# A change to a kernel

A Trainium2 kernel in Tile for eight cores. Each change is traced through the code before it is run; then its result is given, and at the end why.

## The inputs

From the reference program:

~~~python
D_MODEL = 1024
BATCH = 1
SEQ = 256
DEPTH = 2
HG_HEADS = 8
HG_DK = 128
HG_DV = 128
HG_WIDTH = HG_HEADS * HG_DK
HG_CHUNK = 64
ATT_Q_HEADS = 16
ATT_KV_HEADS = 4
ATT_GROUP = ATT_Q_HEADS // ATT_KV_HEADS
ATT_HEAD_DIM = 64
ATT_WIDTH = ATT_Q_HEADS * ATT_HEAD_DIM
ATT_KV_WIDTH = ATT_KV_HEADS * ATT_HEAD_DIM
WINDOW = 128
ATT_BLOCK = 128
ROPE_THETA = 500000.0
ROPE_DIM = ATT_HEAD_DIM // 4
FFN_HIDDEN = ((8 * D_MODEL // 3 + 255) // 256) * 256
EPS = 1e-6
MIN_F = 1e-30
IN_SIZES = (HG_WIDTH, HG_WIDTH, HG_WIDTH, HG_WIDTH, ATT_WIDTH, ATT_KV_WIDTH, ATT_KV_WIDTH, D_MODEL, D_MODEL)
IN_COLS = 4 * HG_WIDTH + ATT_WIDTH + 2 * ATT_KV_WIDTH + 2 * D_MODEL
kernel_name = "hgrn2_swa_sink_gated_hybrid"
_drawn_inputs = setup_float32
def setup_float32(seed: int = 0) -> dict:
    key = jax.random.key(0)
    ks = jax.random.split(key, 16)
    f32 = jnp.float32
    nrm = lambda k, shape, scale: jax.random.normal(k, shape, f32) * scale
    return {
        "x": nrm(ks[0], (BATCH, SEQ, D_MODEL), 1.0),
        "norm1": 1.0 + nrm(ks[1], (DEPTH, D_MODEL), 0.01),
        "w_in": nrm(ks[2], (DEPTH, D_MODEL, IN_COLS), D_MODEL ** -0.5),
        "lb_logits": nrm(ks[3], (DEPTH, HG_WIDTH), 0.5),
        "hg_norm": 1.0 + nrm(ks[4], (DEPTH, HG_WIDTH), 0.01),
        "attn_sinks": nrm(ks[5], (DEPTH, ATT_Q_HEADS), 0.5),
        "w_pa": nrm(ks[6], (DEPTH, HG_WIDTH, D_MODEL), HG_WIDTH ** -0.5),
        "w_pb": nrm(ks[7], (DEPTH, ATT_WIDTH, D_MODEL), ATT_WIDTH ** -0.5),
        "w_o": nrm(ks[8], (DEPTH, D_MODEL, D_MODEL), D_MODEL ** -0.5),
        "norm2": 1.0 + nrm(ks[9], (DEPTH, D_MODEL), 0.01),
        "w_gate": nrm(ks[10], (DEPTH, D_MODEL, FFN_HIDDEN), D_MODEL ** -0.5),
        "w_up": nrm(ks[11], (DEPTH, D_MODEL, FFN_HIDDEN), D_MODEL ** -0.5),
        "w_down": nrm(ks[12], (DEPTH, FFN_HIDDEN, D_MODEL), FFN_HIDDEN ** -0.5),
        "final_norm": 1.0 + nrm(ks[13], (D_MODEL,), 0.01),
    }
def setup_float32(seed=0):
    import zlib
    import numpy as np
    out = dict(_drawn_inputs(seed))
    spreads = {}
    factors = {'norm1': 7.145,
     'lb_logits': 3.563,
     'hg_norm': 8.0,
     'attn_sinks': 6.415,
     'norm2': 5.518,
     'final_norm': 5.487}
    for name, (base, spread) in spreads.items():
        noise = np.random.default_rng([zlib.crc32(name.encode()), seed]).standard_normal(out[name].shape)
        drawn = base * np.exp(spread * noise) if base else spread * noise
        out[name] = __import__('jax').numpy.asarray(drawn.astype(out[name].dtype))
    for name, factor in factors.items():
        out[name] = (out[name] * factor).astype(out[name].dtype)
    return out
def setup_inputs():
    return {k: jnp.asarray(v).astype(jnp.bfloat16) for k, v in setup_float32(0).items()}
~~~

## The kernel

This version passes the check below. Lines that stand in the diff are not repeated here, as marked.

~~~python
import math
import numpy as np
import ml_dtypes
from concourse import mybir
import concourse.bass as bass
ALU = mybir.AluOpType
ACT = mybir.ActivationFunctionType
AX = mybir.AxisListType
BF = mybir.dt.bfloat16
F32 = mybir.dt.float32
GROUP = [list(range(8))]
LN2 = math.log(2.0)
EPS = 1e-6
ZMIN = -69.07755279
PAT = "R p f -> S p R f"
def input_shard_spec():
# ... lines 17 to 23 stand in the diff
def bf(a):
    return np.ascontiguousarray(a).astype(ml_dtypes.bfloat16)
def const_tables():
    u = np.arange(128)[:, None]
    t = np.arange(128)[None, :]
    M = np.zeros((128, 9, 128), np.float32)
    mask = np.zeros((128, 8, 128), np.float32)
    M[:, 0, :] = u > t
    M[:, 8, :] = u <= t
    for i, h in enumerate((64, 32, 16, 8, 4, 2, 1)):
        mid = (t // (2 * h)) * 2 * h + h
        M[:, 1 + i, :] = np.where(t >= mid, (u >= mid) & (u <= t), (u > t) & (u < mid))
# ... lines 36 to 45 stand in the diff
        ang = (np.arange(128) + 128 * h)[:, None].astype(np.float32) * inv[None, :].astype(np.float32)
        c, s = np.cos(ang), np.sin(ang)
        tabs += [c, c, -s, s]
    rope = np.concatenate(tabs, 1).astype(np.float32)
    return bf(cb), rope
def kernel(tc, ins, outs):
    nc = tc.nc
    V, S, T, G = nc.vector, nc.scalar, nc.tensor, nc.gpsimd
    out = outs[0]
    cb_np, rope_np = const_tables()
# ... lines 56 to 124 stand in the diff
        V.memset(kc[:, 2:3], EPS)
        V.memset(kc[:, 3:4], 0.0)
        b40, bm40, beps = kc[:, 0:1], kc[:, 1:2], kc[:, 2:3]
        ones = P.tile([128, 128], BF, name="ones")
        V.memset(ones[:], 1.0)
        pm = P.tile([2, 128], BF, name="pm")
        V.memset(pm[0:2, :], -1.0)
        V.memset(pm[0:1, :], 1.0)
        gps = bank(BF, 1024)
        T.transpose(gps[:, 0:8], gat[0:8, :], ident[0:8, 0:8])
        g1c = P.tile([128, 8], F32, name="g1c")
        V.tensor_copy(out=g1c[:], in_=gps[:, 0:8])
        gps2 = bank(BF, 1024)
        T.transpose(gps2[:, 0:5], gat2[0:5, :], ident[0:5, 0:5])
        gv = P.tile([128, 5], F32, name="gv")
        V.tensor_copy(out=gv[:, 0:5], in_=gps2[:, 0:5])
        def rbuf(nm, shp, dt=BF):
            return P.tile(shp, dt, name=nm)
        X = {}
        for l in range(2):
            for h in range(2):
                if l:
                    X["x", l, h] = rbuf(f"Xx{l}{h}", [128, 8, 128])
                    X["xs", l, h] = rbuf(f"Xxs{l}{h}", [128, 8, 1], F32)
# ... lines 149 to 155 stand in the diff
        keys = list(X.keys())
        late = {}
        def late_consts():
            lbp = bank()
            T.matmul(lbp[:, 0:128], lhsT=pm[:], rhs=lbr[:], start=True, stop=True)
            T.matmul(lbp[:, 128:132], lhsT=ones[0:1, :], rhs=skr[:], start=True, stop=True)
            T.matmul(lbp[:, 256:384], lhsT=ones[0:1, :], rhs=fnr[:], start=True, stop=True)
            d = W.tile([128, 128], F32, name="lbd")
            V.tensor_scalar(d[:], lbp[:, 0:128], -ZMIN, None, ALU.min)
            lb = P.tile([128, 128], F32, name="lb")
            omlb = P.tile([128, 128], F32, name="omlb")
            le = W.tile([128, 128], F32, name="lbe")
            S.activation(le[:], d[:], ACT.Exp)
            ll = W.tile([128, 128], F32, name="lbl")
            S.activation(ll[:], le[:], ACT.Ln, bias=b40, scale=2.0 ** -40)
            S.activation(lb[:], ll[:], ACT.Exp, bias=bm40, scale=-1.0)
            V.tensor_tensor(omlb[:], le[:], lb[:], ALU.mult)
            sink = P.tile([128, 2, 2], F32, name="sink")
            V.tensor_copy(out=sink[:], in_=lbp[:, 128:132].rearrange("p (a b) -> p a b", a=2))
            nsink = P.tile([128, 2, 2], F32, name="nsink")
            V.tensor_scalar(nsink[:], sink[:], -1.0, None, ALU.mult)
            fn = P.tile([128, 128], F32, name="fn")
            V.tensor_copy(out=fn[:], in_=lbp[:, 256:384])
            late.update(lb=lb, omlb=omlb, sink=sink, nsink=nsink, fn=fn)
        st = [dict(), dict()]
        vpad = [[P.tile([128, 192], BF, name=f"vpad{l}{h}") for h in range(2)] for l in range(2)]
        for l in range(2):
            for h in range(2):
                G.memset(vpad[l][h][:], 0.0)
        with tc.collective(replica_groups=GROUP, shared_outs=[X[k][:] for k in keys if not (k[0] in ('oh', 'oa', 'mx', 'x1', 'hd') and k[1])], sems=len(keys)) as cc:
# ... lines 186 to 193 stand in the diff
                lnv = W.tile([128, 1], F32, name="ln" + tag, bufs=4)
                S.activation(lnv[:], ssq, ACT.Ln, bias=beps, scale=1.0 / 1024)
                S.activation(r[:], lnv[:], ACT.Exp, scale=-0.5)
                return r
            def rstd_from(k):
                s = W.tile([128, 1], F32, name="ssq8", bufs=4)
                V.tensor_reduce(s[:], X[k][:].rearrange("p r o -> p (r o)"), AX.X, ALU.add)
                return rstd_of(s[:], "x")
            def init(h):
                s = st[h]
                junk = W.tile([128, 1024], BF, name="junk", tag="E")
                ssq = W.tile([128, 1], F32, name="ssq0")
                S.activation(junk[:], xtok[h][:], ACT.Square, accum_out=ssq[:])
# ... lines 207 to 213 stand in the diff
                s["xT"] = xT
            def own_x(h):
                tp = bank(BF, 1024)
                T.transpose(tp[:, 0:128], xo[:, h, :], ident)
# ... lines 218 to 284 stand in the diff
                kb = qkT[:, 1, :].unsqueeze(1)
                if h == 0:
                    V.tensor_tensor(KE[:], E[:], kb.to_broadcast([128, 8, 128]), ALU.mult)
                    V.tensor_tensor(QE[:, 1:8], E[:, 1:8], qb.to_broadcast([128, 7, 128]), ALU.mult)
                    s["KE"] = KE
                else:
                    V.tensor_tensor(KE[:, 0:7], E[:, 0:7], kb.to_broadcast([128, 7, 128]), ALU.mult)
# ... lines 292 to 298 stand in the diff
                        if j < 7:
                            T.matmul(sc[:, i * 128:(i + 1) * 128], lhsT=KE[:, lv + j, :], rhs=QE[:, lv + j, :],
                                     start=True, stop=True)
                        else:
                            T.matmul(sc[:, i * 128:(i + 1) * 128], lhsT=qkT[:, 1, :], rhs=qkT[:, 0, :],
                                     start=True, stop=True)
                    V.tensor_tensor(Sm[:, 4 * b:4 * b + 4, :], sc[:].rearrange("p (l t) -> p l t", l=4),
                                    msk[:, 4 * b:4 * b + 4, :], ALU.mult)
                if h == 1:
                    scx = bank()
                    T.matmul(scx[:, 0:128], lhsT=st[0]["KE"][:, 0, :], rhs=QE[:, 7, :], start=True, stop=True)
# ... lines 310 to 326 stand in the diff
                ol = W.tile([128, 1], F32, name="ol")
                orr = W.tile([128, 1], F32, name="orr")
                S.activation(ol[:], osq[:], ACT.Ln, bias=beps, scale=1.0 / 128)
# ... lines 330 to 356 stand in the diff
                for i in range(2):
                    for b in range(h + 1):
# ... lines 359 to 364 stand in the diff
                es = W.tile([128, 2], F32, name="es")
                ls = W.tile([128, 2], F32, name="ls")
# ... lines 367 to 388 stand in the diff
                    for b in range(h + 1):
                        T.matmul(oa[:, 0:128], lhsT=vpad[l][b][:, 64 * (1 - i):64 * (1 - i) + 128],
                                 rhs=pT[:, i * nk + b * 128:i * nk + (b + 1) * 128],
                                 start=n == 0, stop=n == 2 * (h + 1) - 1)
                        n += 1
# ... lines 394 to 406 stand in the diff
                    for k in range(8):
                        T.matmul(y[:, i * 128:(i + 1) * 128], lhsT=w[l][:, k, :], rhs=X[nm_, l, h][:, k, :],
                                 start=k == 0, stop=k == 7)
                m1 = W.tile([128, 2, 128], F32, name="m1")
                V.tensor_tensor(m1[:], y[:, 0:256].rearrange("p (a c) -> p a c", a=2), gT[:], ALU.mult)
# ... lines 412 to 419 stand in the diff
                    T.matmul(po[:, 0:128], lhsT=wo[l][:, k, :], rhs=X["mx", l, h][:, k, :], start=k == 0, stop=k == 7)
                def resid(psum, old, g, kx, ks, tag):
                    x1 = W.tile([128, 128], F32, name="xr" + tag, bufs=3)
                    V.tensor_tensor(x1[:], psum, old, ALU.add)
                    xg = W.tile([128, 128], BF, name="xg" + tag)
                    V.tensor_scalar(xg[:], x1[:], g, None, ALU.mult)
                    bcast(kx, xg[:])
                    sq = W.tile([128, 128], BF, name="sq" + tag)
                    S.activation(sq[:], x1[:], ACT.Square)
                    ps = bank()
                    T.matmul(ps[:, 0:1], lhsT=sq[:], rhs=ones[:, 0:1], start=True, stop=True)
                    sp = W.tile([128, 1], F32, name="sp" + tag)
                    S.copy(sp[:], ps[:, 0:1])
                    bcast(ks, sp[:])
                    return x1
                x1 = resid(po[:, 0:128], s["xres"][:], gv[:, l:l + 1], ("x1", l, h), ("x1s", l, h), "a")
                yield
                pg, pu = bank(), bank()
                for w, p in ((wg, pg), (wu, pu)):
                    for k in range(8):
                        T.matmul(p[:, 0:352], lhsT=X["x1", l, h][:, k, :], rhs=w[l][:, k, :], start=k == 0, stop=k == 7)
# ... lines 441 to 473 stand in the diff
                    jk = W.tile([128, 128], BF, name="jk3")
                    sp = W.tile([128, 1], F32, name="spf")
                    S.activation(jk[:], pd[:, 0:128], ACT.Square, accum_out=sp[:])
                    bcast(("fs", 2, h), sp[:])
                    yield
                    rf = rstd_from(("fs", 2, h))
                    ob = xtok[h]
                    V.tensor_scalar(ob[:], X["f", 2, h][:].rearrange("p r c -> p (r c)"), rf[:], None, ALU.mult)
                    nc.sync.dma_start(out=out[0, h * 128:(h + 1) * 128, :], in_=ob[:])
# ... lines 483 to 496 stand in the diff
~~~

## The check

Each version is built for the chip and then run in the instruction-level simulator with its race detector on. The run must end, and the outputs must be finite and agree with the reference within bounds. A version can fail by a data race, a semaphore race, a deadlock, NaN or inf, wrong values, a read of memory that it has not written, or a refusal by the build. The simulator fills memory that was never written with NaN and refuses most reads of bytes that still belong to an earlier tile. Tile gives a tile its slot at its first write; tiles of one tag take their slots in the order in which the code first writes them, while other ready work may be reordered; a deadlock over slots is found when the kernel is built.

## Change 1, to the kernel above

~~~diff
--- before.py
+++ after.py
@@ -17,7 +17,7 @@
     A = ("core_a", "core_b", "hbm")
     return {
         "w_pa": (None, None, A), "w_pb": (None, None, A), "w_o": (None, None, A),
-        "w_gate": (None, None, A), "w_up": (None, None, A), "w_down": (None, None, A),
+        "w_gate": (None, None, A), "w_up": (None, None, A), "w_down": (None, A, None),
         "lb_logits": (None, A), "hg_norm": (None, A), "attn_sinks": (None, A),
         "norm2": (None, A), "final_norm": (A,),
     }
@@ -36,10 +36,9 @@
         mask[:, i, :] = (u // (2 * h) == t // (2 * h)) & (u % (2 * h) < h) & (t % (2 * h) >= h)
     mask[:, 7, :] = u == t
     NEG = -1e30
-    mbA = np.where(t <= u, 0.0, NEG)
     mbB = np.concatenate([np.where(t > u, 0.0, NEG), np.where(t <= u, 0.0, NEG)], 1)
     cb = np.concatenate([np.eye(128), M.reshape(128, -1), mask.reshape(128, -1),
-                         mbA, mbA, mbB, mbB], 1)
+                         mbB], 1)
     inv = 500000.0 ** (-np.arange(8) * 2.0 / 16)
     tabs = []
     for h in range(2):
@@ -56,69 +55,89 @@
     cb_d = nc.inline_tensor(cb_np)
     rope_d = nc.inline_tensor(rope_np)
     with tc.sbuf_pool(name="sb", bufs=1) as P, tc.sbuf_pool(name="wk", bufs=2) as W, \
-            tc.psum_pool(name="ps", bufs=8) as PP:
+            tc.psum_pool(name="ps", bufs=7) as PP:
         def bank(dt=F32, n=512):
             return PP.tile([128, n], dt, name="bk", tag="bk")
         S.preload_act_table_set("natural_log_exp_and_others")
-        pid = nc.sync.partition_id()
+        EN = {"n": []}
+        def wload(dst, src, depth=None):
+            i = nc.sync.dma_start(out=dst, in_=src)
+            if depth and len(EN["n"]) >= depth:
+                tc.add_manual_dep(i.ins, EN["n"][-depth].ins.name, mybir.DependencyInfo(
+                    mybir.DependencyClass.Sync, mybir.DependencyReason.DATA), reason="pace")
+            EN["n"].append(i)
+            return i
         xtok = [P.tile([128, 1024], BF, name=f"xtok{h}") for h in range(2)]
-        for h in range(2):
-            nc.sync.dma_start(out=xtok[h][:], in_=ins["x"][0, h * 128:(h + 1) * 128, :])
         ncb = cb_np.shape[1]
         cb = P.tile([128, ncb], BF, name="cb")
-        S.dma_start(out=cb[:, 0:128], in_=cb_d[:, 0:128])
         gat = P.tile([32, 128], BF, name="gat")
-        S.dma_start(out=gat[0:8, :], in_=ins["norm1"][0].rearrange("(k p) -> k p", p=128))
         gat2 = P.tile([32, 128], BF, name="gat2")
-        S.dma_start(out=gat2[0:2, :], in_=ins["norm2"][:, :])
-        S.dma_start(out=gat2[2:4, :], in_=ins["hg_norm"][:, :])
         win = [P.tile([128, 8, 1024], BF, name=f"win{l}") for l in range(2)]
-        nc.sync.dma_start(out=gat2[4:5, :], in_=ins["norm1"][1, bass.ds(pid * 128, 128)].unsqueeze(0))
         xo = P.tile([128, 2, 128], BF, name="xo")
         lbr = P.tile([2, 128], BF, name="lbr")
         skr = P.tile([1, 4], BF, name="skr")
         fnr = P.tile([1, 128], BF, name="fnr")
         rope = P.tile([128, 2, 2, 16], F32, name="rope")
-        def win_src(l, off, n, kv=False):
-            base = off + ((pid >> 1) * 64 if kv else pid * 128)
-            return ins["w_in"][l][:, bass.ds(base, n)].rearrange("(k p) c -> p k c", p=128)
-        WCOL = [(1024, 128, 0, 0), (0, 128, 128, 0), (2048, 128, 256, 0), (5120, 64, 384, 1), (5376, 64, 448, 1),
-                (3072, 128, 512, 0), (5632, 128, 640, 0), (6656, 128, 768, 0), (4096, 128, 896, 0)]
-        def load_win(l):
-            for off, n, dst, kv in WCOL:
-                nc.sync.dma_start(out=win[l][:, :, dst:dst + n], in_=win_src(l, off, n, kv))
-        load_win(0)
-        nc.sync.dma_start(out=xo[:], in_=ins["x"][0, :, bass.ds(pid * 128, 128)].rearrange("(h p) c -> p h c", p=128))
-        S.dma_start(out=cb[:, 128:], in_=cb_d[:, 128:])
-        S.dma_start(out=rope[:], in_=rope_d[:, :].rearrange("p (a b c) -> p a b c", a=2, b=2))
-        S.dma_start(out=lbr[:], in_=ins["lb_logits"][:, :])
-        S.dma_start(out=skr[:], in_=ins["attn_sinks"][:, :].rearrange("a b -> (a b)").unsqueeze(0))
-        S.dma_start(out=fnr[:], in_=ins["final_norm"][:].unsqueeze(0))
         wpa, wpb, wo, wg, wu, wd = [], [], [], [], [], []
         for l in range(2):
             for lst, nm in ((wpa, "w_pa"), (wpb, "w_pb"), (wo, "w_o")):
                 lst.append(P.tile([128, 8, 128], BF, name=f"{nm}{l}"))
             for lst, nm in ((wg, "w_gate"), (wu, "w_up")):
                 lst.append(P.tile([128, 8, 352], BF, name=f"{nm}{l}"))
-            wd.append(P.tile([88, 8, 4, 128], BF, name=f"w_d{l}"))
-        def load_rest(l):
+            wd.append(P.tile([88, 4, 1024], BF, name=f"w_d{l}"))
+        WCOL = dict(hf=(1024, 128, 0, 0), hq=(0, 128, 128, 0), hi=(2048, 128, 256, 0), ak=(5120, 64, 384, 1),
+                    av=(5376, 64, 448, 1), hg=(3072, 128, 512, 0), ga=(5632, 128, 640, 0), gb=(6656, 128, 768, 0),
+                    aq=(4096, 128, 896, 0))
+        def load_win(l, names, depth=None):
+            for n_ in names.split():
+                off, n, dst, kv = WCOL[n_]
+                base = off + ((pid >> 1) * 64 if kv else pid * 128)
+                wload(win[l][:, :, dst:dst + n],
+                      ins["w_in"][l][:, bass.ds(base, n)].rearrange("(k p) c -> p k c", p=128), depth)
+        def load_sq(l, names, depth=None):
             for t, nm in ((wpa, "w_pa"), (wpb, "w_pb"), (wo, "w_o")):
-                nc.sync.dma_start(out=t[l][:], in_=ins[nm][l].rearrange("(k p) c -> p k c", p=128))
-            for k in range(0, 8, 4):
-                for t, nm in ((wg, "w_gate"), (wu, "w_up")):
-                    nc.sync.dma_start(out=t[l][:, k:k + 4, :],
-                                      in_=ins[nm][l][k * 128:(k + 4) * 128].rearrange("(k p) c -> p k c", p=128))
-            for r in range(0, 8, 4):
-                nc.sync.dma_start(out=wd[l][:, r:r + 4], in_=ins["w_down"][l][r * 352:(r + 4) * 352].rearrange(
-                    "(r p j) c -> p r j c", p=88, j=4))
-        load_rest(0)
-        load_win(1)
-        load_rest(1)
+                if nm in names.split():
+                    wload(t[l][:], ins[nm][l].rearrange("(k p) c -> p k c", p=128), depth)
+        def load_ffn(l, depth=None):
+            for t, nm in ((wg, "w_gate"), (wu, "w_up")):
+                for k in range(0, 8, 4):
+                    wload(t[l][:, k:k + 4, :],
+                          ins[nm][l][k * 128:(k + 4) * 128].rearrange("(k p) c -> p k c", p=128), depth)
+        def load_wd(l, depth=None):
+            for j in range(0, 4, 2):
+                wload(wd[l][:, j:j + 2], ins["w_down"][l].rearrange("(p j) c -> p j c", j=4)[:, j:j + 2], depth)
+        S.dma_start(out=cb[:, 0:128], in_=cb_d[:, 0:128])
+        S.dma_start(out=gat[0:8, :], in_=ins["norm1"][0].rearrange("(k p) -> k p", p=128))
+        S.dma_start(out=gat2[0:2, :], in_=ins["norm2"][:, :])
+        S.dma_start(out=gat2[2:4, :], in_=ins["hg_norm"][:, :])
+        for h in range(2):
+            nc.sync.dma_start(out=xtok[h][:], in_=ins["x"][0, h * 128:(h + 1) * 128, :])
+        pid = nc.sync.partition_id()
+        load_win(0, "hf hq")
+        wload(cb[:, 128:1280], cb_d[:, 128:1280])
+        load_win(0, "hi ak av")
+        wload(cb[:, 1280:], cb_d[:, 1280:])
+        load_win(0, "hg aq")
+        wload(rope[:], rope_d[:, :].rearrange("p (a b c) -> p a b c", a=2, b=2))
+        wload(skr[:], ins["attn_sinks"][:, :].rearrange("a b -> (a b)").unsqueeze(0))
+        load_win(0, "ga gb", 3)
+        wload(gat2[4:5, :], ins["norm1"][1, bass.ds(pid * 128, 128)].unsqueeze(0), 3)
+        load_sq(0, "w_pa w_pb", 3)
+        wload(xo[:], ins["x"][0, :, bass.ds(pid * 128, 128)].rearrange("(h p) c -> p h c", p=128), 3)
+        load_sq(0, "w_o", 3)
+        wload(lbr[:], ins["lb_logits"][:, :], 3)
+        wload(fnr[:], ins["final_norm"][:].unsqueeze(0), 3)
+        load_ffn(0, 3)
+        load_wd(0, 3)
+        load_win(1, "hf hq hi ak av hg aq ga gb", 3)
+        load_sq(1, "w_pa w_pb w_o", 3)
+        load_ffn(1, 3)
+        load_wd(1, 3)
         ident = cb[:, 0:128]
         Mc = cb[:, 128:128 + 9 * 128].rearrange("p (l t) -> p l t", l=9)
         msk = cb[:, 1280:1280 + 1024].rearrange("p (l t) -> p l t", l=8)
-        mbA = cb[:, 2304:2560]
-        mbB = cb[:, 2560:3072]
+        mbA = cb[:, 2432:2560].unsqueeze(1).to_broadcast([128, 2, 128])
+        mbB = cb[:, 2304:2560].unsqueeze(1).to_broadcast([128, 2, 256])
         kc = P.tile([128, 4], F32, name="kc")
         V.memset(kc[:, 0:1], 2.0 ** -40)
         V.memset(kc[:, 1:2], -40 * LN2)
@@ -149,7 +168,7 @@
                 for nm in ("oh", "oa", "mx", "x1"):
                     X[nm, l, h] = X[nm, 0, h] if l else rbuf(f"X{nm}{l}{h}", [128, 8, 128])
                 X["x1s", l, h] = rbuf(f"Xx1s{l}{h}", [128, 8, 1], F32)
-                X["hd", l, h] = X["hd", 0, h] if l else rbuf(f"Xhd{l}{h}", [88, 8, 4, 128])
+                X["hd", l, h] = X["hd", 0, h] if l else rbuf(f"Xhd{l}{h}", [128, 8, 128])
         for h in range(2):
             X["f", 2, h] = rbuf(f"Xf{h}", [128, 8, 128])
             X["fs", 2, h] = rbuf(f"Xfs{h}", [128, 8, 1], F32)
@@ -186,8 +205,8 @@
             sem = {k: cc.sems[i] for i, k in enumerate(keys)}
             def bcast(k, src):
                 dst = X[k]
-                d = dst[:].rearrange("p r j t -> p r (j t)") if k[0] == "hd" else dst[:]
-                inc = cc.remote_dma_broadcast_einops(d, src, remote_sem=sem[k], repeat=PAT)
+                kw = dict(rearrange="R p S f -> S p R f") if k[0] == "hd" else dict(repeat=PAT)
+                inc = cc.remote_dma_broadcast_einops(dst[:], src, remote_sem=sem[k], **kw)
                 cc.wait_inc(sem[k], inc, acquire=[dst[:]])
             def rstd_of(ssq, tag):
                 r = W.tile([128, 1], F32, name="r" + tag, bufs=4)
@@ -207,7 +226,7 @@
                 tp = bank(BF, 1024)
                 for k in range(8):
                     T.transpose(tp[:, k * 128:(k + 1) * 128], xtok[h][:, k * 128:(k + 1) * 128], ident)
-                xT = W.tile([128, 8, 128], BF, name="xT0", tag="KE", bufs=3)
+                xT = W.tile([128, 8, 128], BF, name="xT0")
                 V.tensor_tensor(xT[:], tp[:].rearrange("p (k t) -> p k t", k=8),
                                 g1c[:].unsqueeze(2).to_broadcast([128, 8, 128]), ALU.mult)
                 s["r"] = rstd_of(ssq[:], "x")
@@ -218,67 +237,93 @@
                 xres = P.tile([128, 128], F32, name=f"xres0{h}")
                 S.copy(xres[:], tp[:, 0:128])
                 st[h]["xres"] = xres
-            def sig_chain(z, n, tag):
-                e = W.tile([128, n], F32, name="e" + tag, tag="e1" if tag == "1" else "ee")
-                L = e
-                sg = W.tile([128, n], F32, name="sg" + tag) if tag == "1" else e
+            def silu_parts(z, n, tag):
+                e = W.tile([128, n], F32, name="e" + tag, tag="ee")
                 S.activation(e[:], z, ACT.Exp, scale=-1.0)
-                S.activation(L[:], e[:], ACT.Ln, bias=b40, scale=2.0 ** -40)
-                S.activation(sg[:], L[:], ACT.Exp, bias=bm40, scale=-1.0)
-                return L, sg
+                S.activation(e[:], e[:], ACT.Ln, bias=b40, scale=2.0 ** -40)
+                S.activation(e[:], e[:], ACT.Exp, bias=bm40, scale=-1.0)
+                return e
             def layer(h, l):
                 s = st[h]
                 if l == 0:
                     init(h)
+                    yield
                     xT = s["xT"]
                 else:
                     xT = X["x", l, h]
                 pA = bank()
-                for k in range(8):
-                    T.matmul(pA[:], lhsT=xT[:, k, :], rhs=win[l][:, k, 0:512], start=k == 0, stop=k == 7)
-                if l:
+                def proj(p, c0, lo, hi):
+                    for k in range(8):
+                        T.matmul(p[:, lo:hi], lhsT=xT[:, k, :], rhs=win[l][:, k, c0 + lo:c0 + hi],
+                                 start=k == 0, stop=k == 7)
+                if l == 0:
+                    proj(pA, 0, 0, 128)
+                    r = s["r"][:]
+                    yield
+                    proj(pA, 0, 128, 256)
+                else:
+                    proj(pA, 0, 0, 512)
                     s["r"] = rstd_from(("xs", l, h))
-                r = s["r"][:]
-                yield
-                z1 = W.tile([128, 256], F32, name="z1")
-                V.tensor_scalar(z1[:], pA[:, 0:256], r, ZMIN, ALU.mult, ALU.max)
-                L1, sg1 = sig_chain(z1[:], 256, "1")
+                    r = s["r"][:]
+                zf = W.tile([128, 128], F32, name="zf")
+                V.tensor_scalar(zf[:], pA[:, 0:128], r, ZMIN, ALU.mult, ALU.max)
+                ef = W.tile([128, 128], F32, name="ef")
+                S.activation(ef[:], zf[:], ACT.Exp, scale=-1.0)
+                lf1 = W.tile([128, 128], F32, name="lf1")
+                S.activation(lf1[:], ef[:], ACT.Ln, bias=b40, scale=2.0 ** -40)
+                lf = W.tile([128, 128], BF, name="lf")
+                if l == 0:
+                    V.tensor_scalar(lf[:], lf1[:], 40 * LN2, -1.0, ALU.add, ALU.mult)
+                else:
+                    le = W.tile([128, 128], F32, name="le")
+                    V.tensor_tensor(le[:], ef[:], late["lb"][:], ALU.mult)
+                    S.activation(le[:], le[:], ACT.Ln, bias=b40, scale=2.0 ** -40)
+                    V.tensor_tensor(lf[:], le[:], lf1[:], ALU.subtract)
+                yield
+                qkk = W.tile([128, 2, 128], BF, name="qkk")
+                zq = W.tile([128, 128], F32, name="zq")
+                V.tensor_scalar(zq[:], pA[:, 128:256], r, ZMIN, ALU.mult, ALU.max)
+                lo = h
+                E = W.tile([128, 8, 128], BF, name="E")
+                ebs = []
+                for b in range(2):
+                    eb = bank()
+                    T.matmul(eb[:], lhsT=lf[:], rhs=Mc[:, lo + 4 * b:lo + 4 * b + 4, :], start=True, stop=True)
+                    ebs.append(eb)
+                sq_ = silu_parts(zq[:], 128, "q")
+                S.activation(lf1[:], lf1[:], ACT.Exp, bias=bm40, scale=-1.0)
+                if l == 0:
+                    V.tensor_tensor(qkk[:, 1, :], ef[:], lf1[:], ALU.mult)
+                else:
+                    V.tensor_tensor(ef[:], ef[:], late["omlb"][:], ALU.mult)
+                    V.tensor_tensor(qkk[:, 1, :], ef[:], lf1[:], ALU.mult)
+                V.tensor_tensor(qkk[:, 0, :], zq[:], sq_[:], ALU.mult)
+                for b in range(2):
+                    S.activation(E[:, 4 * b:4 * b + 4, :], ebs[b][:].rearrange("p (l t) -> p l t", l=4), ACT.Exp)
+                if l == 0:
+                    proj(pA, 0, 256, 384)
+                    proj(pA, 0, 384, 512)
                 vb = W.tile([128, 128], BF, name="vb", bufs=4)
                 V.tensor_scalar(vb[:], pA[:, 256:384], r, None, ALU.mult)
                 s["vb"] = vb
                 qk = W.tile([128, 3, 64], BF, name="qk")
-                S.activation(qk[:, 2, :], pA[:, 384:448], ACT.Copy, scale=r)
+                V.tensor_scalar(qk[:, 2, :], pA[:, 384:448], r, None, ALU.mult)
                 V.tensor_scalar(vpad[l][h][:, 64:128], pA[:, 448:512], r, None, ALU.mult)
+                yield
+                tq = bank(BF, 1024)
+                qkT = W.tile([128, 2, 128], BF, name="qkT")
+                for i in (1, 0):
+                    T.transpose(tq[:, i * 128:(i + 1) * 128], qkk[:, i, :], ident)
+                V.tensor_copy(out=qkT[:], in_=tq[:, 0:256].rearrange("p (a t) -> p a t", a=2))
                 pB = bank()
-                for k in range(8):
-                    T.matmul(pB[:], lhsT=xT[:, k, :], rhs=win[l][:, k, 512:1024], start=k == 0, stop=k == 7)
-                yield
-                qkk = W.tile([128, 2, 128], BF, name="qkk")
-                lf = W.tile([128, 128], BF, name="lf")
-                if l == 0:
-                    V.tensor_scalar(lf[:], L1[:, 0:128], 40 * LN2, -1.0, ALU.add, ALU.mult)
-                    V.tensor_scalar(qkk[:, 1, :], sg1[:, 0:128], -1.0, 1.0, ALU.mult, ALU.add)
-                else:
-                    f = W.tile([128, 128], F32, name="f")
-                    V.tensor_tensor(f[:], sg1[:, 0:128], late["omlb"][:], ALU.mult)
-                    V.tensor_tensor(f[:], f[:], late["lb"][:], ALU.add)
-                    lnf = W.tile([128, 128], F32, name="lnf")
-                    S.activation(lnf[:], f[:], ACT.Ln, scale=2.0 ** 50)
-                    V.tensor_scalar(lf[:], lnf[:], -50 * LN2, None, ALU.add)
-                    V.tensor_scalar(qkk[:, 1, :], f[:], -1.0, 1.0, ALU.mult, ALU.add)
-                V.tensor_tensor(qkk[:, 0, :], z1[:, 128:256], sg1[:, 128:256], ALU.mult)
-                lo = h
-                E = W.tile([128, 8, 128], BF, name="E")
-                for b in range(2):
-                    eb = bank()
-                    T.matmul(eb[:], lhsT=lf[:], rhs=Mc[:, lo + 4 * b:lo + 4 * b + 4, :], start=True, stop=True)
-                    S.activation(E[:, 4 * b:4 * b + 4, :], eb[:].rearrange("p (l t) -> p l t", l=4), ACT.Exp)
-                tq = bank(BF, 1024)
-                for i in range(2):
-                    T.transpose(tq[:, i * 128:(i + 1) * 128], qkk[:, i, :], ident)
-                qkT = W.tile([128, 2, 128], BF, name="qkT")
-                V.tensor_copy(out=qkT[:], in_=tq[:, 0:256].rearrange("p (a t) -> p a t", a=2))
-                yield
+                if l == 0:
+                    proj(pB, 512, 0, 128)
+                    yield
+                    proj(pB, 512, 384, 512)
+                    yield
+                else:
+                    proj(pB, 512, 0, 512)
+                    yield
                 QE = W.tile([128, 8, 128], BF, name="QE")
                 KE = W.tile([128, 8, 128], BF, name="KE", bufs=3)
                 qb = qkT[:, 0, :].unsqueeze(1)
@@ -292,7 +337,7 @@
                     V.tensor_tensor(QE[:], E[:], qb.to_broadcast([128, 8, 128]), ALU.mult)
                 lv = 1 - h
                 Sm = W.tile([128, 8, 128], BF, name="Sm")
-                for b in range(2):
+                for b in (1, 0):
                     sc = bank()
                     for i in range(4):
                         j = 4 * b + i
@@ -310,17 +355,33 @@
                     SX = W.tile([128, 128], BF, name="SX")
                     S.copy(SX[:], scx[:, 0:128])
                 yield
+                S.activation(qk[:, 0:2, :], pB[:, 384:512].rearrange("p (a b) -> p a b", a=2), ACT.Copy, scale=r)
+                C16 = rope[:, h, 0, :].unsqueeze(1).to_broadcast([128, 3, 16])
+                t1 = W.tile([128, 3, 16], F32, name="t1")
+                t2 = W.tile([128, 3, 16], F32, name="t2")
+                G.tensor_tensor(t1[:], qk[:, :, 0:16], C16, ALU.mult)
+                G.tensor_tensor(t2[:, :, 0:8], qk[:, :, 8:16],
+                                rope[:, h, 1, 0:8].unsqueeze(1).to_broadcast([128, 3, 8]), ALU.mult)
+                G.tensor_tensor(t2[:, :, 8:16], qk[:, :, 0:8],
+                                rope[:, h, 1, 8:16].unsqueeze(1).to_broadcast([128, 3, 8]), ALU.mult)
+                G.tensor_tensor(qk[:, :, 0:16], t1[:], t2[:], ALU.add)
                 o = bank()
-                for j in range(8):
-                    T.matmul(o[:, 0:128], lhsT=Sm[:, j, :], rhs=vb[:], start=j == 0, stop=(j == 7 and h == 0))
+                for j in (4, 5, 6, 7, 0, 1, 2, 3):
+                    T.matmul(o[:, 0:128], lhsT=Sm[:, j, :], rhs=vb[:], start=j == 4, stop=(j == 3 and h == 0))
                 if h == 1:
                     T.matmul(o[:, 0:128], lhsT=SX[:], rhs=st[0]["vb"][:], start=False, stop=True)
+                ta = bank(BF, 1024)
+                for i in range(3):
+                    T.transpose(ta[0:64, i * 128:(i + 1) * 128], qk[:, i, :], ident)
+                if l == 0:
+                    yield
+                    proj(pB, 512, 128, 256)
+                    proj(pB, 512, 256, 384)
                 z2 = W.tile([128, 384], F32, name="z2", tag="zz")
-                V.tensor_scalar(z2[:], pB[:, 0:384], r, ZMIN, ALU.mult, ALU.max)
-                S.activation(qk[:, 0:2, :], pB[:, 384:512].rearrange("p (a b) -> p a b", a=2), ACT.Copy, scale=r)
-                _, sg2 = sig_chain(z2[:], 384, "2")
+                V.tensor_scalar(z2[:, 0:128], pB[:, 0:128], r, ZMIN, ALU.mult, ALU.max)
+                sgg = silu_parts(z2[:, 0:128], 128, "g")
                 slg = W.tile([128, 128], F32, name="slg")
-                V.tensor_tensor(slg[:], z2[:, 0:128], sg2[:, 0:128], ALU.mult)
+                V.tensor_tensor(slg[:], z2[:, 0:128], sgg[:], ALU.mult)
                 jk2 = W.tile([128, 128], BF, name="jk2")
                 osq = W.tile([128, 1], F32, name="osq")
                 S.activation(jk2[:], o[:, 0:128], ACT.Square, accum_out=osq[:])
@@ -330,27 +391,10 @@
                 S.activation(orr[:], ol[:], ACT.Exp, scale=-0.5)
                 og = W.tile([128, 128], BF, name="og")
                 V.scalar_tensor_tensor(og[:], o[:, 0:128], orr[:], slg[:], ALU.mult, ALU.mult)
-                to = bank(BF, 1024)
-                T.transpose(to[:, 0:128], og[:], ident)
-                oh = W.tile([128, 128], BF, name="oh")
-                V.tensor_scalar(oh[:], to[:, 0:128], gv[:, 2 + l:3 + l], None, ALU.mult)
-                bcast(("oh", l, h), oh[:])
-                yield
-                C16 = rope[:, h, 0, :].unsqueeze(1).to_broadcast([128, 3, 16])
-                t1 = W.tile([128, 3, 16], F32, name="t1")
-                t2 = W.tile([128, 3, 16], F32, name="t2")
-                G.tensor_tensor(t1[:], qk[:, :, 0:16], C16, ALU.mult)
-                G.tensor_tensor(t2[:, :, 0:8], qk[:, :, 8:16],
-                                rope[:, h, 1, 0:8].unsqueeze(1).to_broadcast([128, 3, 8]), ALU.mult)
-                G.tensor_tensor(t2[:, :, 8:16], qk[:, :, 0:8],
-                                rope[:, h, 1, 8:16].unsqueeze(1).to_broadcast([128, 3, 8]), ALU.mult)
-                G.tensor_tensor(qk[:, :, 0:16], t1[:], t2[:], ALU.add)
-                ta = bank(BF, 1024)
-                for i in range(3):
-                    T.transpose(ta[0:64, i * 128:(i + 1) * 128], qk[:, i, :], ident)
                 aT = W.tile([64, 3, 128], BF, name="aT", bufs=3)
                 V.tensor_copy(out=aT[:], in_=ta[0:64, 0:384].rearrange("p (a t) -> p a t", a=3))
                 s["aT"] = aT
+                yield
                 nk = 128 * (1 + h)
                 sc = bank()
                 T.matmul(sc[:, 0:2 * nk], lhsT=ident, rhs=(mbA, mbB)[h], start=True, stop=False)
@@ -359,6 +403,11 @@
                         T.matmul(sc[:, i * nk + b * 128:i * nk + (b + 1) * 128], lhsT=aT[:, i, :],
                                  rhs=st[b]["aT"][:, 2, :], start=False, stop=(i == 1 and b == h))
                 scv = sc[:, 0:2 * nk].rearrange("p (a k) -> p a k", a=2)
+                to = bank(BF, 1024)
+                T.transpose(to[:, 0:128], og[:], ident)
+                oh = W.tile([128, 128], BF, name="oh")
+                V.tensor_scalar(oh[:], to[:, 0:128], gv[:, 2 + l:3 + l], None, ALU.mult)
+                bcast(("oh", l, h), oh[:])
                 yield
                 mx = W.tile([128, 2], F32, name="mx")
                 nm = W.tile([128, 2], F32, name="nm")
@@ -367,22 +416,27 @@
                 V.tensor_reduce(mx[:], scv, AX.X, ALU.max)
                 V.scalar_tensor_tensor(nm[:], mx[:], -0.125, late["nsink"][:, l, :], ALU.mult, ALU.min)
                 V.tensor_tensor(es[:], nm[:], late["sink"][:, l, :], ALU.add)
-                S.activation(es[:], es[:], ACT.Exp)
                 pr = W.tile([128, 2, 256], BF, name="pr")
                 for i in range(2):
                     S.activation(pr[:, i, 0:nk], scv[:, i, :], ACT.Exp, bias=nm[:, i:i + 1], scale=0.125,
                                  accum_out=ls[:, i:i + 1])
+                S.activation(es[:], es[:], ACT.Exp)
                 V.tensor_tensor(ls[:], ls[:], es[:], ALU.add)
                 V.reciprocal(ls[:], ls[:])
                 for i in range(2):
                     V.tensor_scalar(pr[:, i, 0:nk], pr[:, i, 0:nk], ls[:, i:i + 1], None, ALU.mult)
+                V.tensor_scalar(z2[:, 128:384], pB[:, 128:384], r, ZMIN, ALU.mult, ALU.max)
+                sg2 = silu_parts(z2[:, 128:384], 256, "2")
+                sgb = W.tile([128, 2, 128], BF, name="sgb")
+                G.tensor_copy(out=sgb[:], in_=sg2[:].rearrange("p (a c) -> p a c", a=2))
                 tp = bank(BF, 1024)
                 for i in range(2):
                     for b in range(h + 1):
                         T.transpose(tp[:, i * nk + b * 128:i * nk + (b + 1) * 128],
                                     pr[:, i, b * 128:(b + 1) * 128], ident)
                 pT = W.tile([128, 512], BF, name="pT")
-                S.copy(pT[:, 0:2 * nk], tp[:, 0:2 * nk])
+                V.tensor_copy(out=pT[:, 0:2 * nk], in_=tp[:, 0:2 * nk])
+                yield
                 oa = bank()
                 n = 0
                 for i in range(2):
@@ -394,13 +448,13 @@
                 oab = W.tile([128, 128], BF, name="oab")
                 S.copy(oab[:], oa[:, 0:128])
                 bcast(("oa", l, h), oab[:])
-                sgb = W.tile([128, 2, 128], BF, name="sgb")
-                G.tensor_copy(out=sgb[:], in_=sg2[:, 128:384].rearrange("p (a c) -> p a c", a=2))
                 tg = bank(BF, 1024)
                 for i in range(2):
                     T.transpose(tg[:, i * 128:(i + 1) * 128], sgb[:, i, :], ident)
                 gT = W.tile([128, 2, 128], BF, name="gT")
                 S.copy(gT[:], tg[:, 0:256].rearrange("p (a c) -> p a c", a=2))
+                if l == 0:
+                    own_x(h)
                 yield
                 y = bank()
                 for i, (w, nm_) in enumerate(((wpa, "oh"), (wpb, "oa"))):
@@ -412,8 +466,6 @@
                 mxb = W.tile([128, 128], BF, name="mxb")
                 V.tensor_tensor(mxb[:], m1[:, 0, :], m1[:, 1, :], ALU.add)
                 bcast(("mx", l, h), mxb[:])
-                if l == 0:
-                    own_x(h)
                 yield
                 po = bank()
                 for k in range(8):
@@ -441,33 +493,46 @@
                 r2 = rstd_from(("x1s", l, h))
                 z3 = W.tile([128, 352], F32, name="z3", tag="zz")
                 V.tensor_scalar(z3[:], pg[:, 0:352], r2[:], ZMIN, ALU.mult, ALU.max)
-                _, sg3 = sig_chain(z3[:], 352, "3")
+                sg3 = silu_parts(z3[:], 352, "3")
                 ur = W.tile([128, 352], F32, name="ur")
                 V.scalar_tensor_tensor(ur[:], pu[:, 0:352], r2[:], z3[:], ALU.mult, ALU.mult)
                 hd = W.tile([128, 352], BF, name="hd")
                 V.tensor_tensor(hd[:], ur[:], sg3[:], ALU.mult)
+                yield
                 th = bank(BF, 1024)
                 for j in range(4):
                     T.transpose(th[0:88, j * 128:(j + 1) * 128], hd[:].rearrange("p (q j) -> p j q", j=4)[:, j, :], ident)
-                hT = W.tile([88, 512], BF, name="hT")
-                S.copy(hT[:], th[0:88, 0:512])
-                bcast(("hd", l, h), hT[:])
+                hT = W.tile([88, 4, 128], BF, name="hT")
+                thv = th[0:88, 0:512].rearrange("p (j t) -> p j t", j=4)
+                S.copy(hT[:, 0:2], thv[:, 0:2])
+                V.tensor_copy(out=hT[:, 2:4], in_=thv[:, 2:4])
+                hp = W.tile([128, 8, 128], BF, name="hp")
+                for b in range(2):
+                    pd = bank()
+                    for j in range(4):
+                        T.matmul(pd[:], lhsT=hT[:, j, :], rhs=wd[l][:, j, b * 512:(b + 1) * 512],
+                                 start=j == 0, stop=j == 3)
+                    dv = hp[:, 4 * b:4 * b + 4, :]
+                    pv = pd[:].rearrange("p (s c) -> p s c", s=4)
+                    if b == 0:
+                        V.tensor_copy(out=dv, in_=pv)
+                    else:
+                        S.copy(dv, pv)
+                bcast(("hd", l, h), hp[:])
                 yield
                 H = X["hd", l, h]
                 pd = bank()
                 if l == 0:
-                    for k in range(32):
-                        T.matmul(pd[:, 0:128], lhsT=wd[l][:, k // 4, k % 4, :], rhs=H[:, k // 4, k % 4, :],
-                                 start=k == 0, stop=k == 31)
+                    for k in range(8):
+                        T.matmul(pd[:, 0:128], lhsT=H[:, k, :], rhs=ident, start=k == 0, stop=k == 7)
                     s["xres"] = resid(pd[:, 0:128], x1[:], gv[:, 4:5], ("x", 1, h), ("xs", 1, h), "b")
                     yield
                 else:
                     x1b = W.tile([128, 128], BF, name="x1bf")
                     G.tensor_copy(out=x1b[:], in_=x1[:])
                     T.matmul(pd[:, 0:128], lhsT=x1b[:], rhs=ident, start=True, stop=False)
-                    for k in range(32):
-                        T.matmul(pd[:, 0:128], lhsT=H[:, k // 4, k % 4, :], rhs=wd[l][:, k // 4, k % 4, :],
-                                 start=False, stop=k == 31)
+                    for k in range(8):
+                        T.matmul(pd[:, 0:128], lhsT=ident, rhs=H[:, k, :], start=False, stop=k == 7)
                     xf = W.tile([128, 128], BF, name="xf")
                     V.tensor_tensor(xf[:], pd[:, 0:128], late["fn"][:], ALU.mult)
                     bcast(("f", 2, h), xf[:])
@@ -483,14 +548,15 @@
             def half(h):
                 for l in range(2):
                     yield from layer(h, l)
-            a, b = half(0), half(1)
-            done = object()
-            first = True
-            live = [a, b]
-            while live:
-                for g_ in list(live):
-                    if next(g_, done) is done:
-                        live.remove(g_)
-                if first:
-                    late_consts()
-                    first = False
+            with tc.manual_schedule(engines={mybir.EngineType.PE}):
+                a, b = half(0), half(1)
+                done = object()
+                step = 0
+                live = [a, b]
+                while live:
+                    for g_ in list(live):
+                        if next(g_, done) is done:
+                            live.remove(g_)
+                    step += 1
+                    if step == 6:
+                        late_consts()
~~~

### Trace

1. Hunks in order.
 - `w_down` is sharded on axis 1 instead of axis 2.
 - `cb` loses `mbA` and its duplicates.
 - The PSUM pool drops from 8 to 7 slots of tag "bk". Loads go through `wload`, with manual "pace" edges. `wd` becomes [88,4,1024]. `mbA`/`mbB` become broadcast views of `cb`.
 - `Xhd` becomes [128,8,128]. `bcast` uses `rearrange` for "hd".
 - `xT0` gets its own tag.
 - `sig_chain` becomes `silu_parts`. Projections are split by columns and the gate algebra changes. `Sm`/`o` use block order 1,0.
 - The rope block and `ta` move before the gate. `to`/`oh` move after the score matmuls. z2 is filled in two parts. `own_x` moves.
 - The FFN down projection becomes partial sums in `hp`, exchanged, then added.
 - PE gets a manual schedule; `late_consts` runs at step 6.

2. Shard and down projection. FFN_HIDDEN = (2730+255)//256*256 = 2816, so a core holds 352 = 88*4 rows of `w_down`, each 1024 wide. The load `"(p j) c -> p j c"` puts row 4p+j at partition p, index j. The transpose uses `"p (q j) -> p j q"`, so `th[0:88, j*128...]` holds hidden column 4q+j at partition q. The two agree. Both shards take contiguous blocks of 352, so `pd[t, c]` is this core's partial over its own hidden slice for all 1024 columns.

3. Exchange. `hp` is [128,8,128], which is (p, S, f) per sender. `"R p S f -> S p R f"` gives the receiver (p, R, f) = [128,8,128], exactly `Xhd`. In layer 0, `lhsT=H[:, k, :], rhs=ident` sums H transposed to [c,t], which is the layout of `x1` and `xres`. In layer 1, `lhsT=ident, rhs=H` sums [t,c], and `lhsT=x1b, rhs=ident` also gives [t,c]. The flags are k==0 to k==7 in layer 0; in layer 1 the x1b matmul starts the group and k==7 stops it. Rounding is bf16 on eight partials, then an fp32 sum, which is small.

4. Can layer 1's remote write to `X["hd", 0, h]` overtake a layer 0 read? A core sends layer 1 "hd" only after receiving layer 1 "x1" slices from all cores. Each of those was sent after that core consumed layer 1 "x", and its own part of that was computed from `pd`, which reads H of layer 0. The read is ordered before the write. Each key has its own `cc.sems[i]`, so layer 1 does not share a count with layer 0. Closed.

5. `cb` indices. 128+1152 = 1280 and +1024 = 2304; +256 gives 2560 columns. `mbB` at 2304:2560 is [t>u part, t<=u part]. `mbA` at 2432:2560 is the t<=u part, as the old `mbA` was. The broadcast shapes [128,2,128] and [128,2,256] give 256 and 512 columns, matching `sc[:, 0:2 * nk]`. A 3-D rhs into a 2-D output also occurs at `Mc[:, lo + 4 * b:...]`; a repeated free-dimension step only repeats a read.

6. Who writes each weight column? `hf` 0, `hq` 128, `hi` 256, `ak` 384, `av` 448, `hg` 512, `ga` 640, `gb` 768, `aq` 896: all 1024 are covered. `proj` reads `c0+lo:c0+hi`. pA gets 0:128, 128:256, 256:384, 384:512; pB gets 0:128, 384:512, 128:256, 256:384. All are written before their reads; the read of `pB[:, 128:384]` comes two stages after its matmuls.

7. Does a later start=True spoil an earlier group in the same bank? The Trainium skill's PSUM page says first_mm clears bits over the bank and leaves data. Each group here runs k=0..7 to its end before the next starts, and PE order is the code's. In `o`, start is at j==4, first in (4,5,6,7,0,1,2,3), and stop is at j==3 or the SX matmul. In `sc`, one start covers all columns and the rest accumulate. Same-bank accesses by two engines, such as the S and V copies from `th`, are serialized by Tile.

8. Gate algebra. With e=exp(-z), lf1 = ln(1+e)-40ln2. Layer 0: lf = -(lf1+40ln2) = ln f. Then lf1 becomes exp(-lf1-40ln2) = 1/(1+e), and e times that is 1-f. Layer 1: `le` becomes ln(1+lb·e)-40ln2; subtracting gives ln((1+lb·e)/(1+e)). Since lb+(1-lb)/(1+e) is the same fraction, f agrees, and k = e·omlb/(1+e) = 1-f. With z ≥ -69.08, e is at most 1e30 and every product is finite. The in-place rewrite of lf1 follows the lf read as a tracked dependency.

9. PSUM slots, PE in program order. Could eight banks be needed at once? Layer 0, both halves in lockstep:
 - E stage: pA_a, pA_b, plus two `eb` at a time.
 - pB stages: pB_a, pB_b, plus a passing `tq` per half in the first; after step 6 `lbp` makes three.
 - Score stage: the two pB plus `sc` tiles and `scx`, each drained in its stage.
 - `o`/`ta` stage: pB, o, ta per half, held over a yield: six.
 - The next stage allocates no bank; o and ta are read by og and aT.
 - Next: pB and `sc` per half, plus a passing `to`: at most five carried or waiting.
 - FFN: pg and pu are drained before the yield, then th and two pd.
 Six carried banks fit seven. Each drain needs only PE work already issued. Slots come from a free pool and not a strict ring.

10. SBUF tags with bufs=2. `xT0` is two tiles. `qk`, `z2` ("zz"), `lf1`, `ef`, `qkk` each have one live tile per half. "zz" takes z2_a, z2_b, then z3_a after z2_a's last read. "ee" tiles are consumed in their stage. `KE` (3): st[0]["KE"] is read in b's layer 0 before a third reuse. `aT` (3) serves st[0] likewise. "rx" (4): the layer 0 `r` is last read in the gate stage; the fifth allocation is layer 1's. Space: Xhd falls from 16384 to 4096 bytes in all, more than the 4096 each that hp and xT0 add.

11. `late_consts` at step 6 comes after six rounds; the first read of `late["nsink"]` is several stages later. It needs `lbr` and `fnr`, loaded after paced DMAs. Could PE blocked there starve them? The pace edges name only earlier entries of `EN["n"]`, all loads into regions written once. Eleven entries precede the first depth=3 use, so the index exists. No cycle.

12. Cross-core order. PE waits on a broadcast only after earlier program points sent it, and all cores run the same order; so no cross wait. `own_x` now precedes the y stage; `s["xres"]` is read two stages later.

13. Operands. GpSimd touches only SBUF (`qk`, `sg2`, `x1`). Each VectorE op has at most one PSUM tensor. `hT` reads 88 partitions that were written by the four transposes.

14. Weighing. No fault emerges. The riskiest access is the remote write into the reused `Xhd`, closed by the x1 chain in step 4; next is the seven-bank count, closed at six in step 9. What remains is the unseen behaviour of the `rearrange` form and of the manual PE order. The forecast is a pass.

Verdict before the run: it passes the check (chance of passing: 76 in 100).

### Result

The version passed the check.

## Why change 1 passed

A near version deadlocked:

~~~text
concourse.bass_interp.DeadlockException: Deadlock detected!
Tile KE_479 (needed by I-480, InstTensorTensor from kernel.py::336) is waiting for a slot of tag 'KE' (without tag= or offset=, a tile's tag is its name) of pool 'wk' (bufs=3); all of that tag's slots are held by KE_462, xT0_247, xT0_265.
If the tiles on a line above must be live at the same time, raise bufs= for their tag or give some of them another tag.
Core 0, ins I-484, InstMatmult from kernel.py::345 deadlocked waiting for instruction I-480, InstTensorTensor from kernel.py::336 to complete in instruction I-484
[cut]
~~~

From that version to this one:

~~~diff
--- before.py
+++ after.py
@@ -227,5 +227,5 @@
                 for k in range(8):
                     T.transpose(tp[:, k * 128:(k + 1) * 128], xtok[h][:, k * 128:(k + 1) * 128], ident)
-                xT = W.tile([128, 8, 128], BF, name="xT0", tag="KE", bufs=3)
+                xT = W.tile([128, 8, 128], BF, name="xT0")
                 V.tensor_tensor(xT[:], tp[:].rearrange("p (k t) -> p k t", k=8),
                                 g1c[:].unsqueeze(2).to_broadcast([128, 8, 128]), ALU.mult)
~~~

The tightest place is the life of `xT`. In layer 0 the last reads of `xT` are now `proj(pB, 512, 128, 256)` and `proj(pB, 512, 256, 384)`, two stages after `KE` is first written. In the kernel before the change the whole `pB` projection ran before `KE` was made, so `xT0` could share tag `KE`.

The near version keeps `tag="KE", bufs=3` on `xT0`. Its three slots are held by `xT0_247`, `xT0_265` and `KE_462`, half 0's `KE`, which the code writes first. `KE_479`, written by I-480 at line 336, the `KE[:, 0:7]` write of the `else` branch, is half 1's and finds none. The matmul I-484 waits for I-480.

With PE in `tc.manual_schedule`, every release lies behind I-484 in code order: the late `proj` reads of both halves, and the `scx` matmul that reads `st[0]["KE"]`. The wait closes on itself. The message states the slot holders and both instructions; the code gives the last reads.

`name="xT0"` without the tag gives these two tiles two slots of their own (pool `bufs=2`). Tag `KE` then carries layer 0's two tiles, and the third slot is there for layer 1's first. The fourth reuses a slot whose readers are earlier on PE.

The rule, from the message: tiles live together under one tag need as many slots.

On a chip. No chip run of this version is shown, and a pass in the simulator leaves that open.

The trace in hindsight. The forecast was right. Step 10 is the one that bears on the result: it counts `xT0` as two tiles under its own tag and `KE` as three slots, but never follows `xT` to its last reads, so it does not say why the separate tag is needed. Step 14 ranks `Xhd` and the seven banks instead.

Step 10 is false at "the layer 0 `r` is last read in the gate stage": the last read is `V.tensor_scalar(z2[:, 128:384], pB[:, 128:384], r`, in the softmax stage, two yields after `slg` is formed. The four-slot conclusion stands.

The pass settles for the simulator the `rearrange` form and the manual PE order, which step 14 left as unseen behaviour.

To carry over. When matmuls that read a tile are moved later and PE keeps code order, recheck every tag the tile shares: count the tiles live at each first write, and see whether the reads that free a slot come after the matmul that needs it.
